# Two-layer network mixing gated delta-rule, mLSTM and retention heads

A Trainium2 kernel in Tile, and a series of changes to it. Each change is traced through the code, then its result is given.

The kernel runs `DEPTH` layers over 512 tokens of width 1024, of which the first 256 are context and the last 256 reach `out`. In each layer, `proj` splits a weight slice into two F32R halves and accumulates three products for each of eight `k` steps in one PSUM tile, and the mixers build delta-rule, mLSTM and retention heads from these projections. `branch`, `out_proj`, `post_norm` and `mlp` then merge, normalise and feed forward. TensorE writes PSUM tiles of four tags with two slots each; VectorE and ScalarE read them into tagged SBUF tiles, and DMAs on `nc.sync` bring in weights and carry out results. The kernel writes no semaphore itself: Tile derives the waits from the reads and writes of each tile and hands a slot on after the earlier tile's last use.

## The inputs

The reference program's inputs, by name, type and shape:

~~~text
x: float32 [1, 256, 1024]
c: float32 [1, 1024]
ctx: float32 [1, 256, 1024]
c_ctx: float32 [1024]
w_ada: float32 [2, 1024, 6144]
b_ada: float32 [2, 6144]
w_in: float32 [2, 1024, 14384]
conv_w: float32 [2, 5, 3072]
ret_decay: float32 [2, 2, 4]
mlstm_i_bias: float32 [2, 2, 4]
mlstm_f_bias: float32 [2, 2, 4]
gdn_a_log: float32 [2, 2, 8]
gdn_dt_bias: float32 [2, 2, 8]
mlstm_norm_w: float32 [2, 1024]
gdn_norm_w: float32 [2, 128]
w_branch: float32 [2, 3, 1024, 1024]
w_out: float32 [2, 1024, 1024]
ln1_g: float32 [2, 1024]
ln1_b: float32 [2, 1024]
w_mlp1: float32 [2, 1024, 4096]
w_mlp2: float32 [2, 4096, 1024]
ln2_g: float32 [2, 1024]
ln2_b: float32 [2, 1024]
~~~

## The kernel

This version passes the check below. Parts that the changes do not touch are left out, as marked.

~~~python
import math
from contextlib import ExitStack
import numpy as np
import concourse.bass as bass
import concourse.tile as tile
from concourse import mybir
F32 = mybir.dt.float32
F32R = mybir.dt.float32r
BF16 = mybir.dt.bfloat16
AF = mybir.ActivationFunctionType
ALU = mybir.AluOpType
DEPTH = 2
D = 1024
L = 512
NT = 4
ALPHA = (2 * DEPTH) ** 0.25
LN_EPS = 1e-5
RMS_EPS = 1e-6
C_RET = 0
C_ML = 4096
C_GDN = 7184
C_GATE = 11312
NEG = -1e30
_INS = ['x', 'c', 'ctx', 'c_ctx', 'w_ada', 'b_ada', 'w_in', 'conv_w', 'ret_decay', 'mlstm_i_bias',
# ... lines 25 to 74 left out
class Net:
    def __init__(self, ctx, tc, I, out, K, dbg=None):
        self.tc, self.nc, self.I, self.out, self.K = tc, tc.nc, I, out, K
        self.dbg = dbg or {}
        self.uid = 0
        P = lambda n, **kw: ctx.enter_context(tc.tile_pool(name=n, bufs=1, **kw))
        self.sb = P("sb")
        self.ps = P("ps", space=bass.MemoryType.PSUM)
        self.dr = P("dr", space=bass.MemoryType.DRAM)
        self.consts()
    BUFS = dict(raw=2, wh=4, wl=4, ci=2, p=8, t=3, b=6, s1=3, s2=4, mg=8,
                cR=2, cX=2, cXd=2, cS=4, sm=8)
    def T(self, tag, shape=(128, 512), dt=F32, bufs=None):
        self.uid += 1
        return self.sb.tile(list(shape), dt, name=f"{tag}_{self.uid}", tag=tag,
                            bufs=bufs or self.BUFS.get(tag, 1))
    PB = dict(mm=2, tr=2, gr=2, ch=2)
    def PS(self, tag, shape=(128, 512)):
        self.uid += 1
        return self.ps.tile(list(shape), F32, name=f"ps{tag}_{self.uid}", tag="ps" + tag, bufs=self.PB[tag])
    def act(self, out, in_, func=AF.Identity, scale=1.0, bias=0.0, accum=None):
        if accum is None:
            self.nc.scalar.activation(out, in_, func, bias=bias, scale=scale)
        else:
            self.nc.scalar.activation(out, in_, func, bias=bias, scale=scale, accum_out=accum)
    def tt(self, out, a, b, op=ALU.mult, eng=None):
        (eng or self.nc.vector).tensor_tensor(out, a, b, op=op)
    def ts(self, out, a, s1, s2=None, op0=ALU.mult, op1=None, eng=None):
        if op1 is None:
            (eng or self.nc.vector).tensor_scalar(out, a, s1, None, op0=op0)
        else:
            (eng or self.nc.vector).tensor_scalar(out, a, s1, s2, op0=op0, op1=op1)
    def stt(self, out, a, s, b, op0=ALU.mult, op1=ALU.add):
        self.nc.vector.scalar_tensor_tensor(out, a, s, b, op0=op0, op1=op1)
    def tp(self, out, in_, ident=None):
        self.nc.tensor.transpose(out, in_, ident if ident is not None else self.ident)
    def mm(self, out, lhsT, rhs, start=True, stop=True):
        self.nc.tensor.matmul(out, lhsT, rhs, start=start, stop=stop)
    def dump(self, name, ap):
        if name in self.dbg:
            self.nc.sync.dma_start(self.dbg[name], ap)
    def consts(self):
# ... lines 117 to 138 left out
        for j in range(4):
            im = self.dr.tile([8, 129, 128], F32, name=f"img{j}", tag=f"img{j}", bufs=1)
# ... lines 141 to 147 left out
    def diag(t):
        return bass.AP(tensor=t.tensor, offset=t.offset, ap=[[2064, 64], [128, 16], [1, 16]])
    def rpow(self, out, in_, eps, n):
        self.ts(out, in_, eps, op0=ALU.add)
        e = self.mhalf
        if n > 1:
            e = e.to_broadcast([128, n]) if len(out.shape) == 2 else None
        self.tt(out, out, e, op=ALU.pow, eng=self.nc.gpsimd)
    def split(self, hi, lo, src):
        self.nc.scalar.copy(hi, src)
        self.tt(lo, src, hi.bitcast(F32), op=ALU.subtract)
    def W(self, ap):
        n = ap.shape[1]
        raw = self.T("raw", (128, 8, n))
        self.nc.sync.dma_start(raw, ap.rearrange("(k p) n -> p k n", p=128))
        hi = self.T("wh", (128, 8, n), F32R)
        lo = self.T("wl", (128, 8, n), F32R)
        self.split(hi, lo, raw)
        return hi, lo
    def mm3(self, ps, w, xs, t0=0, n=L):
        hi, lo = w
        xh, xl = xs
        for k in range(8):
            a, b = xh[k][:, t0:t0 + n], xl[k][:, t0:t0 + n]
            self.mm(ps, hi[:, k, :], a, start=(k == 0), stop=False)
            self.mm(ps, hi[:, k, :], b, start=False, stop=False)
            self.mm(ps, lo[:, k, :], a, start=False, stop=(k == 7))
    def proj(self, ap, xs, t0=0):
        n = L - t0
        w = self.W(ap)
        ps = self.PS("mm")[:, :n]
        self.mm3(ps, w, xs, t0, n)
        return ps
# ... lines 181 to 199 left out
    def ada(self, l, sec):
# ... lines 201 to 226 left out
        self.modc[l, sec] = mc
    def stats(self, src, n, eps=LN_EPS):
        nch = (n + 511) // 512
        st = self.T("sm", (128, nch, 6))
        for j in range(nch):
            self.nc.vector.bn_stats(st[:, j, :], src[:, j * 512:min(n, (j + 1) * 512)])
        mv = self.T("sm", (128, 2))
        self.nc.vector.bn_aggr(mv, st)
        rs = self.T("sm", (128, 1))
        self.rpow(rs, mv[:, 1:2], eps, 1)
        return mv, rs
    def ln_T(self, l, src, s_shift, s_scale, tiles):
        sh, sc = self.modc[l, s_shift], self.modc[l, s_scale]
        hh = [self.T(f"hh{k}", dt=F32R) for k in range(8)]
        hl = [self.T(f"hl{k}", dt=F32R) for k in range(8)]
        for pr in range(2):
            if 2 * pr not in tiles:
                continue
            which = 1 - pr
            xn = []
            for t in (2 * pr, 2 * pr + 1):
                mv, rs = self.stats(src[t], 1024)
                o = self.T("b", (128, 1024))
                self.ts(o, src[t], mv[:, 0:1], rs, op0=ALU.subtract, op1=ALU.mult)
                xn.append(o)
            c = slice(256 * pr, 256 * pr + 256)
            for k2 in range(4):
                ps = self.PS("tr").rearrange("p (k n) -> p k n", k=2)
                for kk in range(2):
                    for ti in range(2):
                        k = 2 * k2 + kk
                        self.tp(ps[:, kk, ti * 128:(ti + 1) * 128], xn[ti][:, k * 128:(k + 1) * 128])
                for kk in range(2):
                    k = 2 * k2 + kk
# ... lines 261 to 266 left out
    def post_norm(self, uT, resid, g, b, tiles, out=None):
        nc = self.nc
        gt = self.T("b", (128, 1024))
        nc.sync.dma_start(gt, g.partition_broadcast(128))
        bt = self.T("b", (128, 1024))
        nc.sync.dma_start(bt, b.partition_broadcast(128))
        res = {}
        for t in tiles:
            r = resid(t)
            for hf in range(2):
                ps = self.PS("tr").rearrange("p (k n) -> p k n", k=4)
                for k in range(4):
                    self.tp(ps[:, k, :], uT[hf * 4 + k][:, t * 128:(t + 1) * 128])
                sl = r[:, hf * 512:(hf + 1) * 512]
                self.stt(sl, sl, ALPHA, ps.rearrange("p k n -> p (k n)"))
            mv, rs = self.stats(r, 1024)
            self.ts(r, r, mv[:, 0:1], rs, op0=ALU.subtract, op1=ALU.mult)
            self.tt(r, r, gt)
            self.tt(r, r, bt, op=ALU.add)
            if out is not None and t >= 2:
                nc.sync.dma_start(out[(t - 2) * 128:(t - 1) * 128, :], r)
            res[t] = r
        return res
    def small(self, l):
# ... lines 291 to 305 left out
        nc.gpsimd.memset(pr, 0.0)
        col = lambda a: a.rearrange("d h -> (d h)").unsqueeze(1)
        nc.sync.dma_start(pr[0:16, 0:1], col(I['gdn_dt_bias'][l]))
        nc.sync.dma_start(pr[32:40, 0:1], col(I['mlstm_f_bias'][l]))
        nc.sync.dma_start(pr[64:72, 0:1], col(I['mlstm_i_bias'][l]))
        nc.sync.dma_start(pr[0:16, 1:2], col(I['gdn_a_log'][l]))
        self.act(pr[0:40, 2:3], pr[0:40, 1:2], AF.Exp)
        self.ts(pr[0:40, 2:3], pr[0:40, 2:3], -1.0)
        sgn = self.sgn[0:40, 0:1]
        self.tt(pr[0:40, 3:4], pr[0:40, 0:1], sgn)
        R = lambda: self.T("p", (128, 512))
        xs, u, t, Ln = R(), R(), R(), R()
        q = slice(0, 40)
        self.act(xs[q], ps[q], AF.Identity, scale=sgn, bias=pr[q, 3:4])
        self.act(t[q], xs[q], AF.Abs)
        self.act(t[q], t[q], AF.Exp, scale=-1.0)
        self.ts(u[q], t[q], 1.0, op0=ALU.add)
        self.act(Ln[q], u[q], AF.Ln)
        self.stt(t[q], u[q], -1.0, t[q], op0=ALU.add, op1=ALU.subtract)
        self.act(u[q], Ln[q], AF.Exp, scale=-1.0)
        self.tt(t[q], t[q], u[q])
        self.stt(xs[q], xs[q], 0.0, Ln[q], op0=ALU.max, op1=ALU.add)
        self.tt(xs[q], xs[q], t[q], op=ALU.subtract)
        self.ts(xs[q], xs[q], pr[q, 2:3])
        bt = R()
        self.act(bt[96:112], ps[96:112], AF.Tanh, scale=0.5)
        self.ts(bt[96:112], bt[96:112], 0.5, 0.5, op0=ALU.mult, op1=ALU.add)
        ir = R()
        m = slice(32, 40)
        self.ts(ir[m], ps[64:72], pr[64:72, 0:1], op0=ALU.add)
        gb = self.T("gb", (128, 2, 4, 16))
        for w_, (rows, src) in enumerate(((slice(0, 16), xs), (slice(96, 112), bt))):
            pg = self.PS("tr")[:, :64].rearrange("p (c n) -> p c n", c=4)
            for c in range(4):
                self.tp(pg[:, c, :], src[rows, c * 128:(c + 1) * 128], self.ident[rows, rows])
            nc.vector.tensor_copy(gb[:, w_], pg)
        self.gtok, self.btok = gb[:, 0], gb[:, 1]
        pc = self.PS("tr")[:, :128].rearrange("p (w c n) -> p w c n", w=2, c=4)
        for d in range(2):
            hs = slice(8 * d, 8 * d + 8)
            self.mm(pc[:, 0, :, hs], self.tri[d], self.gtok[:, :, hs])
        self.mm(pc[:, 1], self.ones, self.gtok)
        gs = self.T("gs", (128, 5, 4, 16))
        self.ngc, self.negc, self.egc, self.egl, self.edl = (gs[:, j] for j in range(5))
        self.ts(self.ngc, pc[:, 0], -1.0)
        self.act(self.egc, pc[:, 0], AF.Exp)
        self.act(self.egl, pc[:, 1], AF.Exp)
        self.tt(self.edl, pc[:, 1], self.ngc, op=ALU.add)
        self.act(self.edl, self.edl, AF.Exp)
        self.ts(self.negc, self.egc, -1.0)
        lf = xs
        Bf, Bb = R(), u
        scan = nc.vector.tensor_tensor_scan
        scan(Bf[m], lf[m], lf[m], 0.0, ALU.add, ALU.min)
        rv = lambda a, s: a[m, 256 * s:256 * s + 256][:, ::-1]
        scan(rv(Bb, 0), rv(lf, 0), rv(lf, 0), 0.0, ALU.add, ALU.min)
        scan(rv(Bb, 1), rv(lf, 1), rv(lf, 1), Bb[m, 0:1], ALU.add, ALU.min)
        s1, s2 = self.sgn[m, 1:2], self.sgn[m, 2:3]
        self.ts(Bf[m], Bf[m], s1)
        self.stt(Bf[m], Bb[m], s2, Bf[m])
# ... lines 366 to 374 left out
        self.act(Bf[m], Bf[m], AF.Exp, scale=-1.0)
        pa = self.PS("tr")[:, :64].rearrange("p (w c n) -> p w c n", w=2, c=4)
        for c in range(4):
            self.tp(pa[:, 0, c, :], a[m, c * 128:(c + 1) * 128], self.ident[m, 32:40])
            self.tp(pa[:, 1, c, :], Bf[m, c * 128:(c + 1) * 128], self.ident[m, 32:40])
        ae = self.T("ae", (128, 2, 4, 8))
        nc.vector.tensor_copy(ae, pa)
        self.atok, self.emm = ae[:, 0], ae[:, 1]
        self.mrow = Mf
        cw = self.T("sc1", (120, 128))
        nc.sync.dma_start(cw, I['conv_w'][l].rearrange("t (k p) -> (t k) p", p=128))
        pw = self.PS("tr")[:, :120]
        self.tp(pw, cw, self.ident[:120, :120])
        self.cw = self.T("cw", (128, 5, 24))
        self.ts(self.cw, pw.rearrange("p (t k) -> p t k", t=5), 0.5)
        nw = self.T("sc1", (9, 128))
        nc.sync.dma_start(nw[0:8, :], I['mlstm_norm_w'][l].rearrange("(k p) -> k p", p=128))
        nc.sync.dma_start(nw[8:9, :], I['gdn_norm_w'][l:l + 1, :])
        pn = self.PS("tr")[:, :9]
        self.tp(pn, nw, self.ident[:9, :9])
        self.nw = self.T("nw", (128, 9))
        self.ts(self.nw, pn, 0.5)
# ... lines 397 to 401 left out
    def gdn_proj(self, l, h):
        nc = self.nc
        w = self.I['w_in'][l]
        S = {}
        for j, nm in enumerate(("q", "k", "v")):
            c0 = C_GDN + j * 1024 + h * 128
            t0 = 256 if (l == 1 and nm == "q") else 0
            sg = range(1 if t0 else 0, 2)
            ps = self.proj(w[:, c0:c0 + 128], self.h, t0)
# ... lines 411 to 429 left out
    def silu2(self, ap):
        t0 = self.t0
        ps = self.proj(ap, self.h, t0)
        g = self.T("p")
        self.act(g[:, t0:], ps, AF.Tanh, scale=0.5)
        self.stt(g[:, t0:], g[:, t0:], 1.0, ps, op0=ALU.add, op1=ALU.mult)
        return g
    def gdn_mid(self, l, h, S):
# ... lines 438 to 440 left out
        q0 = qc[0]
        cs = lambda c: slice(c * 128, (c + 1) * 128)
        ss = self.T("ss", (128, 2, 4), bufs=2)
        if l == 1:
            nc.gpsimd.memset(ss, 1.0)
        jk = self.T("jk", (128, 128), bufs=1)
        psk = self.PS("tr").rearrange("p (c n) -> p c n", c=4)
        for c in kc:
            self.tp(psk[:, c, :], S["k"][:, cs(c)])
        kt = self.T("mg", (128, 4, 128))
        nc.scalar.copy(kt, psk)
        for c in kc:
            self.act(jk, kt[:, c, :], AF.Square, accum=ss[:, 0, c:c + 1])
        psq = self.PS("tr").rearrange("p (c n) -> p c n", c=4)
        for c in qc:
            self.tp(psq[:, c, :], S["q"][:, cs(c)])
        for c in qc:
            self.act(jk, psq[:, c, :], AF.Square, accum=ss[:, 1, c:c + 1])
        rs = self.T("rs", (128, 2, 4), bufs=3)
        self.ts(ss, ss, RMS_EPS, op0=ALU.add)
        self.tt(rs.rearrange("p a b -> p (a b)"), ss.rearrange("p a b -> p (a b)"),
                self.mhalf.to_broadcast([128, 8]), op=ALU.pow, eng=nc.gpsimd)
        irs = self.T("irs", (128, 4), bufs=2)
        self.tt(irs, ss[:, 0], rs[:, 0])
# ... lines 465 to 467 left out
        for d in range(2):
            self.tt(bs[:, 0, d, :], self.btok[:, :, 8 * d + h], rs2)
            self.tt(bs[:, 1, d, :], bs[:, 0, d, :], self.edl[:, :, 8 * d + h])
        psv = self.PS("tr").rearrange("p (c n) -> p c n", c=4)
        for c in kc:
            self.tp(psv[:, c, :], S["v"][:, cs(c)])
        vt = self.T("mg", (128, 4, 128))
        for c in kc:
# ... lines 476 to 478 left out
        for c in kc:
            self.mm(kk[:, c, :], S["k"][:, cs(c)], S["k"][:, cs(c)])
            if c in qc:
                self.mm(qk[:, c, :], S["k"][:, cs(c)], S["q"][:, cs(c)])
        N = self.T("b", (128, 8, 128))
        at = self.T("b", (128, 8, 128))
        for d in range(2):
            rb = self.PS("ch").rearrange("p (c n) -> p c n", c=4)
            self.mm(rb, self.identb, self.negm[d].unsqueeze(1).to_broadcast([128, 4, 128]), start=True, stop=False)
            for c in kc:
                self.mm(rb[:, c, :], self.gtok[:, c, 8 * d + h:8 * d + h + 1].to_broadcast([128, 128]), self.tri[d],
                        start=False, stop=(c == 3))
            de = self.T("s2", (128, 4, 128))
# ... lines 492 to 496 left out
    def gdn_inv(self, l, h, S):
        nc = self.nc
        N = S["N"]
        nd = self.dr.tile([8, 129, 128], F32, name=f"nd{l}_{h}", tag="nd", bufs=2)
# ... lines 501 to 504 left out
        U = self.T("iu", (64, 16, 16), bufs=1)
        eng.tensor_copy(U[0:32], a[0:32])
        eng.tensor_copy(U[32:64], a[32:64].rearrange("p a b -> p b a"))
        Y = self.T("iy", (64, 16, 16))
        tm = self.T("it", (64, 16, 16), bufs=1)
        eng.memset(Y, 0.0)
        eng.memset(bass.AP(tensor=Y.tensor, offset=Y.offset, ap=[list(Y.ap[0]), [17, 16]]), 1.0)
        for s in range(15, 0, -1):
            n = 16 - s
            tv = tm[:, 0:s, 0:n]
            eng.tensor_tensor(tv, U[:, 0:s, s:s + 1].to_broadcast([64, s, n]),
                              Y[:, s:s + 1, s:16].to_broadcast([64, s, n]), op=ALU.mult)
            eng.tensor_tensor(Y[:, 0:s, s:16], Y[:, 0:s, s:16], tv, op=ALU.subtract)
        X = self.T("ix", (64, 16, 16))
        eng.tensor_copy(X[0:32], Y[0:32].rearrange("p a b -> p b a"))
        eng.tensor_copy(X[32:64], Y[32:64])
        eng.tensor_copy(Y[32:64], X[32:64].rearrange("p a b -> p b a"))
        im = self.imgs[2 * (self.img_n % 2):2 * (self.img_n % 2) + 2]
        self.img_n += 1
        YZ = []
        for s_, i_ in zip((Y, X), im):
            nc.sync.dma_start(self.diag(i_), s_)
            f = self.T("b", (128, 8, 128))
            nc.sync.dma_start(f, i_[:, 0:128, :].rearrange("u p i -> p u i"))
            YZ.append(f)
        Yf, Zf = YZ
        for lv, s in enumerate((16, 32)):
            bv = lambda t: t.rearrange("p u (g w i) -> p u g w i", w=2, i=s)
            W1 = self.T("b", (128, 8, 128))
            nc.gpsimd.memset(W1, 0.0)
            W1v, Yv, Zv, Nv = bv(W1), bv(Yf), bv(Zf), bv(N)
            g = 64 // s
            pw = self.PS("tr").rearrange("p (u g i) -> p u g i", u=8, g=g)
            for u in range(8):
                d = u // 4
                self.mm(pw[:, u], N[:, u, :], Zv[:, u, :, d, :])
            mk = self.mmask.rearrange("p m (g w i) -> p m g w i", w=2, i=s)
            for d in range(2):
                for c in range(4):
                    u = 4 * d + c
                    self.tt(W1v[:, u, :, d, :], pw[:, u], mk[:, 2 * lv + d, :, d, :])
            py = self.PS("tr").rearrange("p (u g i) -> p u g i", u=8, g=g)
            pz = self.PS("tr").rearrange("p (u g i) -> p u g i", u=8, g=g)
            for u in range(8):
                d = u // 4
                self.mm(py[:, u], W1[:, u, :], Yv[:, u, :, 1 - d, :])
                self.mm(pz[:, u], Yf[:, u, :], W1v[:, u, :, d, :])
            for d in range(2):
                for c in range(4):
                    u = 4 * d + c
                    self.tt(Yv[:, u, :, 1 - d, :], Yv[:, u, :, 1 - d, :], py[:, u], op=ALU.add)
                    self.tt(Zv[:, u, :, d, :], Zv[:, u, :, d, :], pz[:, u], op=ALU.add)
        A, B = slice(0, 64), slice(64, 128)
        pw = self.PS("tr")[:, :256].rearrange("p (c i) -> p c i", c=4)
        for c in range(4):
            self.mm(pw[B, c, :], N[A, c, B], Zf[A, c, A])
            self.mm(pw[A, c, :], N[B, 4 + c, A], Zf[B, 4 + c, B])
        W1 = self.T("w1", (128, 4, 64), bufs=1)
        self.act(W1, pw, AF.Copy, scale=-1.0)
        py = self.PS("tr")[:, :256].rearrange("p (c i) -> p c i", c=4)
        for c in range(4):
            self.mm(py[A, c, :], W1[B, c, :], Yf[B, c, B])
            self.mm(py[B, c, :], W1[A, c, :], Yf[A, 4 + c, A])
        nc.scalar.copy(Yf[A, 0:4, B], py[A])
        nc.scalar.copy(Yf[B, 4:8, A], py[B])
        S["Y"] = Yf
    def gdn_chain(self, l, h, S):
        nc = self.nc
        cs = lambda c: slice(c * 128, (c + 1) * 128)
        o = self.T("mg", (128, 4, 128))
        S["o"] = o
        need = [0, 1, 2, 3] if l == 0 else [2, 3]
        seen = set()
        st = [None, None]
        order = [[0, 1, 2, 3], [1, 0, 3, 2]]
        for step in range(4):
            for d in range(2):
# ... lines 582 to 584 left out
                pc = self.PS("ch").rearrange("p (c n) -> p c n", c=4)
                if s0 is not None:
                    self.mm(pc[:, 0, :], S["k"][:, cs(c)], s0)
                    r = self.T("cR", (128, 128))
                    self.stt(r, pc[:, 0, :], self.negc[:, c, dh:dh + 1], S["vt"][:, c, :])
# ... lines 590 to 592 left out
                if step < 3:
# ... lines 594 to 597 left out
                    if s0 is None:
                        nc.vector.tensor_copy(sn, pc[:, 2, :])
                    else:
                        self.stt(sn, s0, self.egl[:, c, dh:dh + 1], pc[:, 2, :])
                    st[d] = sn
                if c in need:
# ... lines 604 to 606 left out
                    self.mm(po[:, 0, :], S["at"][:, u, :], x)
                    if s0 is not None:
                        self.mm(po[:, 1, :], S["q"][:, cs(c)], s0)
                    if c in seen:
                        self.tt(o[:, c, :], po[:, 0, :], o[:, c, :], op=ALU.add)
                        if s0 is not None:
                            self.stt(o[:, c, :], po[:, 1, :], self.egc[:, c, dh:dh + 1], o[:, c, :])
                    else:
                        seen.add(c)
                        nc.scalar.copy(o[:, c, :], po[:, 0, :])
                        if s0 is not None:
                            self.stt(o[:, c, :], po[:, 1, :], self.egc[:, c, dh:dh + 1], o[:, c, :])
    def gdn_out(self, l, h, S):
# ... lines 620 to 628 left out
        sv = self.T("sv", (128, 4), bufs=2)
        q = slice(c0, 4)
        self.ts(sv[:, q], rs[:, 1, q], 128 ** -0.5)
        s2 = self.T("sv2", (128, 4), bufs=2)
# ... lines 633 to 636 left out
        on = self.T("mg", (128, 4, 128))
        self.tt(on[:, q, :], o[:, q, :], sv[:, q].unsqueeze(2).to_broadcast([128, n, 128]))
        ps = self.PS("tr")
        for c in range(c0, 4):
            self.tp(ps[:, c * 128:(c + 1) * 128], on[:, c, :])
        self.gate_out(h, ps, S["g"], self.nw[:, 8:9])
    def gate_out(self, k, ps, g, scale, add1=False):
        t0 = self.t0
        yf = self.T("s2")
        if add1:
            self.stt(yf[:, t0:], g[:, t0:], 1.0, ps[:, t0:], op0=ALU.add, op1=ALU.mult)
        else:
            self.tt(yf[:, t0:], ps[:, t0:], g[:, t0:])
        yh = self.T(f"yh{k}", dt=F32R)
        yl = self.T(f"yl{k}", dt=F32R)
        self.act(yh[:, t0:], yf[:, t0:], AF.Identity, scale=scale)
        self.stt(yl[:, t0:], yf[:, t0:], scale, yh[:, t0:].bitcast(F32), op0=ALU.mult, op1=ALU.subtract)
        self.yh[k], self.yl[k] = yh, yl
    def copy_proj(self, ap, t0=0, scale=None):
        ps = self.proj(ap, self.h, t0)
        o = self.T("p")
        if scale is None:
            self.nc.scalar.copy(o[:, t0:], ps)
        else:
            self.act(o[:, t0:], ps, AF.Copy, scale=scale)
        return o
    def ml_proj(self, l, h):
        w = self.I['w_in'][l]
        c0 = C_ML
        S = {}
# ... lines 667 to 680 left out
    def vtok(self, vT):
        V = self.T("b", (128, 4, 256))
        for hf in range(2):
            ps = self.PS("tr").rearrange("p (c n) -> p c n", c=2)
            for ci in range(2):
                c = 2 * hf + ci
                for j in range(2):
                    self.tp(ps[:, ci, j * 128:(j + 1) * 128], vT[j][:, c * 128:(c + 1) * 128])
            self.nc.scalar.copy(V[:, 2 * hf:2 * hf + 2, :], ps)
        return V
    def ml_scan(self, l, h, S):
        nc = self.nc
        t0 = self.t0
        V = self.vtok(S["v"])
        q, k = S["q"], S["k"]
        it = list(range(t0 // 128, 4))
        cs = lambda c: slice(c * 128, (c + 1) * 128)
        ST = []
        for j in range(4):
            i0 = t0 if j < 2 else 256
            ps = self.PS("tr")
            self.mm(ps[:, i0:], k[:, cs(j)], q[:, i0:])
            if j < 3:
                s = self.T("t", (128, 512))
            if j < 2:
                nc.scalar.copy(s[:, i0:], ps[:, i0:])
                ST.append(lambda r, s=s: s[:, r])
            else:
                o_ = 256 * (j - 2)
                nc.scalar.copy(s[:, o_:o_ + 256], ps[:, i0:])
                ST.append(lambda r, s=s, o_=o_: s[:, r.start - 256 + o_:r.stop - 256 + o_])
        o = self.T("b", (128, 4, 256))
        for d in range(2):
            dh = 4 * d + h
            m = slice(32, 40)
            nm = self.PS("ch")
            self.mm(nm[:, t0:], self.nident[m, 32 + dh:33 + dh].to_broadcast([8, 128]), self.mrow[m, t0:])
            O = [self.PS("gr").rearrange("p (c n) -> p c n", c=2) if a >= it[0] // 2 else None for a in range(2)]
            dn = self.PS("ch")[:, :4]
            jo = [0, 1, 2, 3] if d == 0 else [1, 0, 3, 2]
            opened = set()
            last = {}
            tg = {}
            for n_, j in enumerate(jo):
                tg[j] = [i for i in jo[n_:] if i in it]
                for i in tg[j]:
                    last[i] = j
            for n_, j in enumerate(jo):
                if j in it:
                    nc.tensor.matmul(nm[:, cs(j)], self.identb, self.negm[d], start=False, stop=True,
                                     skip_group_check=True)
                W = self.T("s2", (128, 512))
                tl = sorted(tg[j])
                runs = []
                for i in tl:
                    if runs and runs[-1][1] == i:
                        runs[-1][1] = i + 1
                    else:
                        runs.append([i, i + 1])
                for a, b in runs:
                    r = slice(a * 128, b * 128)
                    E = self.T("s2")
                    self.act(E[:, r], nm[:, r], AF.Exp, bias=self.atok[:, j, dh:dh + 1])
                    self.tt(W[:, r], E[:, r], ST[j](r))
                for i in tl:
                    self.nc.tensor.matmul(O[i // 2][:, i % 2, :], W[:, cs(i)], V[:, j, :], skip_group_check=True,
                                          start=(i // 2 not in opened), stop=(last[i] == j))
                    self.nc.tensor.matmul(dn[:, i:i + 1], W[:, cs(i)], self.ones[:, 0:1], skip_group_check=True,
                                          start=(not opened), stop=(last[i] == j))
                    opened.add(i // 2)
            r = self.T("mr", (128, 4), bufs=2)
            q_ = slice(it[0], 4)
            self.act(r[:, q_], dn[:, q_], AF.Abs)
            self.tt(r[:, q_], r[:, q_], self.emm[:, q_, dh], op=ALU.max)
            nc.vector.reciprocal(r[:, q_], r[:, q_])
            for i in it:
                src = O[i // 2][:, i % 2, :]
                if d == 0:
                    self.act(o[:, i, :], src, AF.Identity, scale=r[:, i:i + 1])
                else:
                    self.stt(o[:, i, :], src, r[:, i:i + 1], o[:, i, :])
        S["o"] = o
    def head_ln(self, o, it):
        st = self.T("hst", (128, 4, 6), bufs=2)
        mv = self.T("hmv", (128, 4, 2), bufs=2)
        for i in it:
            self.nc.vector.bn_stats(st[:, i, :], o[:, i, :])
            self.nc.vector.bn_aggr(mv[:, i, :], st[:, i, :])
        rs = self.T("hrs", (128, 4), bufs=2)
        q = slice(it[0], 4)
        self.ts(rs[:, q], mv[:, q, 1], LN_EPS, op0=ALU.add)
        self.tt(rs[:, q], rs[:, q], self.mhalf.to_broadcast([128, len(it)]), op=ALU.pow, eng=self.nc.gpsimd)
        for i in it:
            self.ts(o[:, i, :], o[:, i, :], mv[:, i, 0:1], rs[:, i:i + 1], op0=ALU.subtract, op1=ALU.mult)
    def head_T(self, h, o, g, it, scale, add1):
        for j in range(2):
            ps = self.PS("tr")
            for i in it:
                self.tp(ps[:, i * 128:(i + 1) * 128], o[:, i, j * 128:(j + 1) * 128])
            k = 2 * h + j
            self.gate_out(k, ps, g[j], scale(k), add1)
    def ml_out(self, l, h, S):
        it = list(range(self.t0 // 128, 4))
        self.head_ln(S["o"], it)
        self.head_T(h, S["o"], S["g"], it, lambda k: self.nw[:, k:k + 1], True)
    def rope(self, ps, ax, o, t0, scale):
        rp = self.ropet
        if t0 == 0:
            self.act(o[:, 0:256], ps[:, 0:256], AF.Copy, scale=scale)
        x = ps[:, 256 - t0:512 - t0]
        tm = self.T("s1", (128, 256))
        self.stt(tm[0:64], x[64:128], scale, rp[64:128, ax, 1, :], op0=ALU.mult, op1=ALU.mult)
        self.stt(tm[64:128], x[0:64], scale, rp[0:64, ax, 1, :], op0=ALU.mult, op1=ALU.mult)
        self.stt(o[:, 256:], x, scale, rp[:, ax, 0, :], op0=ALU.mult, op1=ALU.mult)
        self.tt(o[:, 256:], o[:, 256:], tm, op=ALU.add)
    def ret_begin(self, l):
        nc = self.nc
        rp = self.T("b", (128, 2, 2, 256))
        nc.sync.dma_start(rp, self.K['rope'])
        self.ropet = rp
    def ret_proj(self, l, h):
        w = self.I['w_in'][l]
        S = {}
# ... lines 804 to 820 left out
    def ret_scan(self, l, h, S):
        nc = self.nc
        t0 = self.t0
        it = list(range(t0 // 128, 4))
        cs = lambda c: slice(c * 128, (c + 1) * 128)
        lf, lb = self.lg[:, h:h + 1], self.lg[:, 4 + h:5 + h]
        ds = self.T("b", (128, 2, 384))
        def tab(j):
            t = self.T("s2", (128, 384))
            nc.sync.dma_start(t, self.K['toep'][:, j, :])
            return t
        for a in range(2):
            t = tab(2 * a)
            self.act(ds[:, a, :], t, AF.Exp, scale=lf)
            t = tab(2 * a + 1)
            self.act(t, t, AF.Exp, scale=lb)
            self.tt(ds[:, a, :], ds[:, a, :], t, op=ALU.add if a else ALU.mult)
        t = tab(4)
        self.tt(ds[:, 0, :], ds[:, 0, :], t, op=ALU.add)
        V = self.vtok(S["v"])
        O = [self.PS("gr").rearrange("p (c n) -> p c n", c=2) if a >= it[0] // 2 else None for a in range(2)]
        for j in range(4):
            i0 = t0 if j < 2 else 256
            ps = self.PS("tr")
            for ax in range(2):
                self.mm(ps[:, i0:], S["k"][ax][:, cs(j)], S["q"][ax][:, i0:], start=(ax == 0), stop=(ax == 1))
            W = self.T("s2", (128, 512))
            o_ = 128 - 128 * (j % 2)
            if j < 2 and t0 == 0:
                self.tt(W.rearrange("p (s n) -> p s n", s=2), ps.rearrange("p (s n) -> p s n", s=2),
                        ds[:, :, o_:o_ + 256])
            else:
                self.tt(W[:, 256:], ps[:, 256:], ds[:, 1 if j < 2 else 0, o_:o_ + 256])
            for i in it:
                if i < 2 and j >= 2:
                    continue
                self.nc.tensor.matmul(O[i // 2][:, i % 2, :], W[:, cs(i)], V[:, j, :], start=(j == 0 and i % 2 == 0),
                                      stop=(j == (1 if i < 2 else 3)), skip_group_check=True)
        o = self.T("b", (128, 4, 256))
        for a in range(2):
            if O[a] is not None:
                nc.scalar.copy(o[:, 2 * a:2 * a + 2, :], O[a])
        S["o"] = o
    def ret_out(self, l, h, S):
        it = list(range(self.t0 // 128, 4))
        self.head_ln(S["o"], it)
        self.head_T(h, S["o"], S["g"], it, lambda k: 0.5, False)
    def branch(self, l, order, b):
        t0 = self.t0
        for k in range(8):
            self.dump(f"y{l}_{b}_{k}", self.yh[k].bitcast(F32))
        for f in range(8):
            c0 = C_GATE + b * 1024 + f * 128
            ps = self.proj(self.I['w_in'][l][:, c0:c0 + 128], self.h, t0)
            t = self.T("s1")
            self.act(t[:, t0:], ps, AF.Tanh, scale=0.5)
            ps = self.proj(self.I['w_branch'][l, b][:, f * 128:(f + 1) * 128], (self.yh, self.yl), t0)
            if order == 0:
                self.mg[f] = self.T("mg")
                self.stt(self.mg[f][:, t0:], t[:, t0:], 1.0, ps, op0=ALU.add, op1=ALU.mult)
            else:
                self.stt(t[:, t0:], t[:, t0:], 1.0, ps, op0=ALU.add, op1=ALU.mult)
                self.tt(self.mg[f][:, t0:], self.mg[f][:, t0:], t[:, t0:], op=ALU.add)
    def gate_evict(self, out, ps, mc, f, t0):
        for w in range(2):
            a = 256 * w
            if a < t0:
                continue
            self.act(out[:, a:a + 256], ps[:, a - t0:a - t0 + 256], AF.Identity, scale=mc[:, f, 1 - w:2 - w])
    def out_proj(self, l):
        t0 = self.t0
        mh, ml = [], []
        for k in range(8):
            hi = self.T(f"yh{k}", dt=F32R)
            lo = self.T(f"yl{k}", dt=F32R)
            self.act(hi[:, t0:], self.mg[k][:, t0:], AF.Copy, scale=0.5)
# ... lines 897 to 906 left out
    def mlp(self, l):
        t0 = self.t0
        acc = [None] * 8
        for q in range(4):
            ah, al = [], []
            for j in range(8):
# ... lines 913 to 916 left out
                self.tt(r[:, t0:], r[:, t0:], r[:, t0:])
                hi = self.T(f"yh{j}", dt=F32R)
                lo = self.T(f"yl{j}", dt=F32R)
                self.nc.scalar.copy(hi[:, t0:], r[:, t0:])
# ... lines 921 to 937 left out
    def run(self):
# ... lines 939 to 942 left out
        def load(t):
            r = self.T("b", (128, 1024))
            src = I['ctx'][0] if t < 2 else I['x'][0]
            nc.sync.dma_start(r, src[(t % 2) * 128:(t % 2 + 1) * 128, :])
            return r
        xt = {t: load(t) for t in range(4)}
        xd = self.dr.tile([256, 1024], F32, name="xd", tag="xd", bufs=1)
        for l in range(DEPTH):
# ... lines 951 to 953 left out
            if l == 0:
                self.dump("h", self.h[0][3].bitcast(F32))
            self.small(l)
            self.yh, self.yl, self.mg = [None] * 8, [None] * 8, [None] * 8
            self.mixers(l)
            for s in (2, 3, 4):
# ... lines 960 to 964 left out
                def resid(t):
                    r = self.T("b", (128, 1024))
                    nc.sync.dma_start(r, xd[(t - 2) * 128:(t - 1) * 128, :])
                    return r
            xt = self.post_norm(uT, resid, I['ln1_g'][l], I['ln1_b'][l], lat)
            self.dump(f"x1_{l}", xt[2])
            self.h = self.ln_T(l, xt, 3, 4, lat)
            uT = None
# ... lines 973 to 980 left out
    def mixers(self, l):
        items = [("g", h) for h in range(8)] + [("m", h) for h in range(4)] + [("r", h) for h in range(4)]
        S = {}
# ... lines 984 to 1014 left out
def build(nc, tc, I, out, K, dbg=None):
    with ExitStack() as ctx:
        Net(ctx, tc, I, out, K, dbg).run()
def kernel(**inputs):
# ... lines 1019 to 1022 left out
    for name in _INS:
        a = np.ascontiguousarray(inputs[name])
        arrays[f"in_{name}_dram"] = a
        I[name] = nc.dram_tensor(f"in_{name}_dram", a.shape, mybir.dt.from_np(a.dtype), kind="ExternalInput").ap()
    for name, a in shape_constants().items():
        arrays[f"const_{name}_dram"] = a
        K[name] = nc.dram_tensor(f"const_{name}_dram", a.shape, mybir.dt.from_np(a.dtype), kind="ExternalInput").ap()
    out = nc.dram_tensor("out_0_dram", (1, 256, 1024), F32, kind="ExternalOutput").ap()
# ... lines 1031 to 1035 left out
~~~

## The check

Each version is built for the chip and then run in the instruction-level simulator with its race detector on. The run must end, and the outputs must be finite and agree with the reference within bounds. A version can fail by a data race (a PSUM bank conflict among them), a semaphore race, a deadlock, NaN or inf, wrong values, a read of memory that it has not written, or a refusal by the build. The simulator fills memory that was never written with NaN and refuses most reads of bytes that still belong to an earlier tile. Tile gives a tile its slot at its first write; tiles of one tag take their slots in the order in which the code first writes them, while other ready work may be reordered; a deadlock over slots is found when the kernel is built.

## Change 1, to the kernel above

~~~diff
--- before.py
+++ after.py
@@ -718,12 +718,13 @@
             O = [self.PS("gr").rearrange("p (c n) -> p c n", c=2) if a >= it[0] // 2 else None for a in range(2)]
             dn = self.PS("ch")[:, :4]
             jo = [0, 1, 2, 3] if d == 0 else [1, 0, 3, 2]
-            opened = set()
+            first = {}
             last = {}
             tg = {}
             for n_, j in enumerate(jo):
                 tg[j] = [i for i in jo[n_:] if i in it]
                 for i in tg[j]:
+                    first.setdefault(i, j)
                     last[i] = j
             for n_, j in enumerate(jo):
                 if j in it:
@@ -743,11 +744,9 @@
                     self.act(E[:, r], nm[:, r], AF.Exp, bias=self.atok[:, j, dh:dh + 1])
                     self.tt(W[:, r], E[:, r], ST[j](r))
                 for i in tl:
-                    self.nc.tensor.matmul(O[i // 2][:, i % 2, :], W[:, cs(i)], V[:, j, :], skip_group_check=True,
-                                          start=(i // 2 not in opened), stop=(last[i] == j))
-                    self.nc.tensor.matmul(dn[:, i:i + 1], W[:, cs(i)], self.ones[:, 0:1], skip_group_check=True,
-                                          start=(not opened), stop=(last[i] == j))
-                    opened.add(i // 2)
+                    kw = dict(start=(first[i] == j), stop=(last[i] == j))
+                    self.nc.tensor.matmul(O[i // 2][:, i % 2, :], W[:, cs(i)], V[:, j, :], skip_group_check=True, **kw)
+                    self.nc.tensor.matmul(dn[:, i:i + 1], W[:, cs(i)], self.ones[:, 0:1], skip_group_check=True, **kw)
             r = self.T("mr", (128, 4), bufs=2)
             q_ = slice(it[0], 4)
             self.act(r[:, q_], dn[:, q_], AF.Abs)
@@ -854,7 +853,7 @@
             for i in it:
                 if i < 2 and j >= 2:
                     continue
-                self.nc.tensor.matmul(O[i // 2][:, i % 2, :], W[:, cs(i)], V[:, j, :], start=(j == 0 and i % 2 == 0),
+                self.nc.tensor.matmul(O[i // 2][:, i % 2, :], W[:, cs(i)], V[:, j, :], start=(j == 0),
                                       stop=(j == (1 if i < 2 else 3)), skip_group_check=True)
         o = self.T("b", (128, 4, 256))
         for a in range(2):
@@ -867,8 +866,6 @@
         self.head_T(h, S["o"], S["g"], it, lambda k: 0.5, False)
     def branch(self, l, order, b):
         t0 = self.t0
-        for k in range(8):
-            self.dump(f"y{l}_{b}_{k}", self.yh[k].bitcast(F32))
         for f in range(8):
             c0 = C_GATE + b * 1024 + f * 128
             ps = self.proj(self.I['w_in'][l][:, c0:c0 + 128], self.h, t0)
~~~

The change gives each column `i` of `O` and `dn` in `ml_scan` its own `start` flag, sets `start` for every `i` at `j == 0` in `ret_scan`, and drops the `dump` loop from `branch`. Two things are to be checked: whether in `ml_scan` no `start` matmul precedes a later accumulation into another column of its bank, and whether the same holds for `O` in `ret_scan`.

In `ml_scan`, each `O[a]` is a `gr` tile viewed as two columns of 256 fp32, so `i = 2` and `i = 3` share the 2 KiB bank of `O[1]`. For `d == 0`, `tg[0]` holds every `i` of `it`, so `first[i]` is 0 throughout. At `j = 0` the matmul for `i = 2` starts, and then the one for `i = 3`.

The Trainium skill's page "PSUM — Partial Sum Buffer" states that a starting matmul clears the written bits of its whole bank, and that a later non-starting one overwrites where a bit is clear. At `j = 1`, `i = 2` therefore replaces its `j = 0` product. With `t0 = 0`, `dn` starts columns 0, 1, 2, 3 in one bank, so columns 1 and 2 also lose `j = 0`.

In `ret_scan`, `i = 1` and `i = 3` now start after `i = 0` and `i = 2`, whose `j = 0` sums are overwritten at `j = 1`. That is a second fault; `items` lists the `"m"` heads before the `"r"` heads. The values stay finite and are wrong.

Verdict: it gives wrong values.

Result: the version gave wrong values.

~~~text
output 0 (1, 256, 1024): relative error 1.430e-01 (under 2e-2 is asked for); farthest at (0, 8, 136): -2.816596746444702 for -5.581610679626465
~~~

## Change 2, to the kernel above

~~~diff
--- before.py
+++ after.py
@@ -540,9 +540,8 @@
                 self.mm(pw[:, u], N[:, u, :], Zv[:, u, :, d, :])
             mk = self.mmask.rearrange("p m (g w i) -> p m g w i", w=2, i=s)
             for d in range(2):
-                for c in range(4):
-                    u = 4 * d + c
-                    self.tt(W1v[:, u, :, d, :], pw[:, u], mk[:, 2 * lv + d, :, d, :])
+                us = slice(4 * d, 4 * d + 4)
+                self.tt(W1v[:, us, :, d, :], pw[:, us], mk[:, 2 * lv + d, :, d, :].unsqueeze(1).to_broadcast([128, 4, g, s]))
             py = self.PS("tr").rearrange("p (u g i) -> p u g i", u=8, g=g)
             pz = self.PS("tr").rearrange("p (u g i) -> p u g i", u=8, g=g)
             for u in range(8):
@@ -550,10 +549,9 @@
                 self.mm(py[:, u], W1[:, u, :], Yv[:, u, :, 1 - d, :])
                 self.mm(pz[:, u], Yf[:, u, :], W1v[:, u, :, d, :])
             for d in range(2):
-                for c in range(4):
-                    u = 4 * d + c
-                    self.tt(Yv[:, u, :, 1 - d, :], Yv[:, u, :, 1 - d, :], py[:, u], op=ALU.add)
-                    self.tt(Zv[:, u, :, d, :], Zv[:, u, :, d, :], pz[:, u], op=ALU.add)
+                us = slice(4 * d, 4 * d + 4)
+                self.tt(Yv[:, us, :, 1 - d, :], Yv[:, us, :, 1 - d, :], py[:, us], op=ALU.add)
+                self.tt(Zv[:, us, :, d, :], Zv[:, us, :, d, :], pz[:, us], op=ALU.add)
         A, B = slice(0, 64), slice(64, 128)
         pw = self.PS("tr")[:, :256].rearrange("p (c i) -> p c i", c=4)
         for c in range(4):
~~~

The change replaces the per-chunk `tt` calls on `W1v`, `Yv` and `Zv` in `gdn_inv` with one call per direction over four chunks. Two things are to be checked: whether the broadcast of `mk` pairs each element of `pw[:, us]` with the mask element it met before, and whether the slices `us` of `Yv`, `Zv`, `py` and `pz` cover the same elements in the same order.

`mk[:, 2 * lv + d, :, d, :]` has shape `[128, g, s]` and contains no `c`. `unsqueeze(1).to_broadcast([128, 4, g, s])` repeats it over the chunk dimension with step 0. `pw` is laid out as `(u g i)` with `g = 64 // s`: 4 by 16 at `lv = 0` and 2 by 32 at `lv = 1`, hence 64 columns per `u`. Element `(u, g, i)` of `pw[:, us]` meets mask element `(g, i)` for each of four `u`. Each operand has three free dimensions, which fits the 3-D patterns of `tensor_tensor`, and only `pw` comes from PSUM.

`us` is 0 to 3 and then 4 to 7, the values that `4 * d + c` took. `Yv[:, us, :, 1 - d, :]` and `py[:, us]` both run over `u`, `g`, `i`, which makes 256 pairs; `Zv` and `pz` do likewise with `d`. Input and output of each in-place add are one pattern, so every element is read for its own write only. All sixteen matmuls into `py` and `pz` stand above the adds, and Tile orders the adds behind their reads of `Yf`.

Verdict: it passes the check.

Result: the version passed the check.

## Change 3, to the kernel above

~~~diff
--- before.py
+++ after.py
@@ -333,12 +333,12 @@
         ir = R()
         m = slice(32, 40)
         self.ts(ir[m], ps[64:72], pr[64:72, 0:1], op0=ALU.add)
+        pg = self.PS("tr")[:, :128].rearrange("p (w c n) -> p w c n", w=2, c=4)
+        for c in range(4):
+            self.tp(pg[:, 0, c, :], xs[0:16, c * 128:(c + 1) * 128], self.ident[0:16, 0:16])
+            self.tp(pg[:, 1, c, :], bt[96:112, c * 128:(c + 1) * 128], self.ident[96:112, 96:112])
         gb = self.T("gb", (128, 2, 4, 16))
-        for w_, (rows, src) in enumerate(((slice(0, 16), xs), (slice(96, 112), bt))):
-            pg = self.PS("tr")[:, :64].rearrange("p (c n) -> p c n", c=4)
-            for c in range(4):
-                self.tp(pg[:, c, :], src[rows, c * 128:(c + 1) * 128], self.ident[rows, rows])
-            nc.vector.tensor_copy(gb[:, w_], pg)
+        nc.vector.tensor_copy(gb, pg)
         self.gtok, self.btok = gb[:, 0], gb[:, 1]
         pc = self.PS("tr")[:, :128].rearrange("p (w c n) -> p w c n", w=2, c=4)
         for d in range(2):
~~~

The change puts the transposes of `xs` and `bt` in `small` into one PSUM tile `pg` and fills `gb` with a single copy. Two things are to be checked: whether every transpose into the shared bank leaves the columns written by the others intact until the copy, and whether the layout of `pg` gives `self.gtok` and `self.btok` the values they held before.

`tp` contracts over the partitions of its input. `xs[0:16, ...]` occupies partitions 0 to 15 and `bt[96:112, ...]` partitions 96 to 111, so the two transposes use the array's 32-row tiles at 0 and 96. Each writes 128 partitions by 16 fp32 columns. At `c = 0` these are columns 0 to 15 and 64 to 79 of `pg`, whose 512 bytes lie in one bank.

The Trainium skill's page "PSUM — Partial Sum Buffer" says that different row tiles cannot access one bank at the same time, that PSUM must be guarded by bank and quadrant rather than by address, and that software must order them. The two `tp` calls at `c = 0` follow each other on TensorE. The second reads `bt` and `self.ident`, neither of which the first writes, and it writes columns that the first does not touch, so no wait on the first transpose's completion arises from shared elements. Issue order alone stands between the two, and it lets row tiles overlap. Both write all four quadrants: a collision on the chip too.

The layout itself holds: `pg` and `gb` are both `(2, 4, 16)` per partition, with `xs` at `w = 0` and `bt` at `w = 1`. The race on `pg` comes before that copy.

Verdict: it fails with a data race.

Result: the version failed with a data race.

~~~text
PsumBankConflict: PSUM bank conflict (core 0): PE WRITE(pstr_142_530) and the earlier PE WRITE(pstr_142_530) both use PSUM bank 1, partitions 0-31, and nothing orders them: the earlier instruction is PE instruction #170 and engine PE is only synchronized with PE instructions through #165. PSUM collision: two Tensor Engine matmuls from different row tiles (stationary operands at SBUF partitions 0 and 96, tiling mode 32x128) write the same PSUM bank quadrant (partitions 0-127 and 0-127) without ordering. The PE array runs different row tiles of one tiling mode concurrently; on trn2 this is NRT error 1004 (PSUM_COLLISION) at 4 or more fp32 columns per matmul and silently wrong sums at 1-2 columns. Order the two with a semaphore wait, or put them on different banks. (neuron-cc's scheduler fences such pairs, in a pass concourse does not run; Tile serializes the accesses to each PSUM bank.)
[cut]
~~~

## Change 4, to the kernel above

This one passes the check and is taken as given; later changes start from it.

~~~diff
--- before.py
+++ after.py
@@ -867,8 +867,6 @@
         self.head_T(h, S["o"], S["g"], it, lambda k: 0.5, False)
     def branch(self, l, order, b):
         t0 = self.t0
-        for k in range(8):
-            self.dump(f"y{l}_{b}_{k}", self.yh[k].bitcast(F32))
         for f in range(8):
             c0 = C_GATE + b * 1024 + f * 128
             ps = self.proj(self.I['w_in'][l][:, c0:c0 + 128], self.h, t0)
~~~

## Change 5, on top of change 4

~~~diff
--- before.py
+++ after.py
@@ -718,12 +718,13 @@
             O = [self.PS("gr").rearrange("p (c n) -> p c n", c=2) if a >= it[0] // 2 else None for a in range(2)]
             dn = self.PS("ch")[:, :4]
             jo = [0, 1, 2, 3] if d == 0 else [1, 0, 3, 2]
-            opened = set()
+            first = {}
             last = {}
             tg = {}
             for n_, j in enumerate(jo):
                 tg[j] = [i for i in jo[n_:] if i in it]
                 for i in tg[j]:
+                    first.setdefault(i, j)
                     last[i] = j
             for n_, j in enumerate(jo):
                 if j in it:
@@ -743,11 +744,9 @@
                     self.act(E[:, r], nm[:, r], AF.Exp, bias=self.atok[:, j, dh:dh + 1])
                     self.tt(W[:, r], E[:, r], ST[j](r))
                 for i in tl:
-                    self.nc.tensor.matmul(O[i // 2][:, i % 2, :], W[:, cs(i)], V[:, j, :], skip_group_check=True,
-                                          start=(i // 2 not in opened), stop=(last[i] == j))
-                    self.nc.tensor.matmul(dn[:, i:i + 1], W[:, cs(i)], self.ones[:, 0:1], skip_group_check=True,
-                                          start=(not opened), stop=(last[i] == j))
-                    opened.add(i // 2)
+                    kw = dict(start=(first[i] == j), stop=(last[i] == j))
+                    self.nc.tensor.matmul(O[i // 2][:, i % 2, :], W[:, cs(i)], V[:, j, :], skip_group_check=True, **kw)
+                    self.nc.tensor.matmul(dn[:, i:i + 1], W[:, cs(i)], self.ones[:, 0:1], skip_group_check=True, **kw)
             r = self.T("mr", (128, 4), bufs=2)
             q_ = slice(it[0], 4)
             self.act(r[:, q_], dn[:, q_], AF.Abs)
~~~

The change replaces the `opened` set in `ml_scan` with a `first` map, so that each column `i` of `O` and `dn` starts at its own first `j`. Two things are to be checked: whether each column of `O[i // 2]` keeps accumulating after the other column of its bank starts, and whether each column of `dn` keeps accumulating after the starts of the other columns.

For `d == 1`, `jo` is `[1, 0, 3, 2]`. With `t0 = 0`, `tg[1]` holds all four `i`, so `first[i]` is 1 for each, and `tl` sorts them. At `j = 1` the matmuls for `i = 0, 1, 2, 3` all carry `start`. `O[0]` is one 2 KiB bank of two 256-column halves. By the Trainium skill's page "PSUM — Partial Sum Buffer", a start clears the written bits of the whole bank, not its data, so the start for `i = 1` clears the bits of `i = 0`. At `j = 0`, `tg[0]` is `[0, 3, 2]`: the matmul for `i = 0` finds clear bits and overwrites its `j = 1` term. In `O[1]`, `i = 2` loses its `j = 1` term the same way and ends with three of four terms.

`dn` holds four single columns in one bank. After the four starts only column 3 has its bits set. At `j = 0`, columns 0 and 2 overwrite and column 3 adds. For `d == 0` the starts fall at `j = 0`, and column 1 of `dn` drops that term while `O[0]` keeps it for `i = 1`, so numerator and denominator disagree. The quotient in `o` is finite and wrong.

Verdict: it gives wrong values.

Result: the version gave wrong values.

~~~text
output 0 (1, 256, 1024): relative error 1.426e-01 (under 2e-2 is asked for); farthest at (0, 8, 136): -2.838974714279175 for -5.581610679626465
~~~
